# A change to a kernel

A Trainium2 kernel in Tile. Each change is traced through the code before it is run; then its result is given, and at the end why.

## The inputs

From the reference program:

~~~python
D_MODEL = 1024
BATCH = 1
SEQ = 512
DEPTH = 1
MEM_LEN = 256
HG_HEADS = 4
HG_DK = 128
HG_DV = 128
HG_WIDTH = HG_HEADS * HG_DV
HG_CHUNK = 64
SG_GROUPS = 4
SG_DIM = 128
SG_WIDTH = SG_GROUPS * SG_DIM
SG_CHUNK = 128
MIX_WIDTH = HG_WIDTH + SG_WIDTH
IN_WIDTH = 4 * HG_WIDTH + 2 * SG_WIDTH
X_HEADS = 4
X_HEAD_DIM = D_MODEL // X_HEADS
D_FF = 2816
ALPHA = (2.0 * DEPTH) ** 0.25
BETA = (8.0 * DEPTH) ** -0.25
LN_EPS = 1e-5
GRID_W = 64
CTX_LEN = 256
D_BRANCH = D_MODEL // 2
NA_HEAD_DIM = 64
NA_HEADS = D_BRANCH // NA_HEAD_DIM
WIN_ROWS = 8
WIN_COLS = 16
Q_COLS = 16
BAND_COLS = min(Q_COLS + WIN_COLS, GRID_W)
SHORT_CONV_W = 3
CONF_CONV_W = 31
N_BRANCH = 3
EPS = 1e-6
NEG_INF = -1e30
A_Q = 0 * D_BRANCH
A_K = 1 * D_BRANCH
A_V = 2 * D_BRANCH
A_Z = 3 * D_BRANCH
B_B = 4 * D_BRANCH
B_C = 5 * D_BRANCH
B_V = 6 * D_BRANCH
B_Z = 7 * D_BRANCH
C_GLU = 8 * D_BRANCH
C_Z = 10 * D_BRANCH
GATES = 11 * D_BRANCH
D_IN = GATES + N_BRANCH * D_MODEL
_drawn_inputs = setup_inputs
def setup_inputs(seed=0):
    out = dict(first_inputs(seed))
    for name, value in second_inputs(seed + 1).items():
        if name != "x":
            out[name + "_2"] = value
    return out
def setup_inputs(seed=0):
    import zlib
    import numpy as np
    out = dict(_drawn_inputs(seed))
    spreads = {}
    factors = {'ln1_b': 3.6,
     'hg_norm_g': 3.753,
     'sg_ln_g': 5.224,
     'sg_ln_b': 8.0,
     'sg_b_s': 3.923,
     'ln2_b': 4.285,
     'mem_ln_g': 8.0,
     'mem_ln_b': 8.0,
     'ln3_b': 4.113,
     'ln4_b': 4.294,
     'ctx_2': 3.162,
     'q_norm_g_2': 8.0,
     'k_norm_g_2': 8.0,
     'rpb_2': 41.192,
     'conv_conf_b_2': 8.0,
     'ln_conf_g_2': 6.695,
     'ln_conf_b_2': 26.2}
    for name, (base, spread) in spreads.items():
        noise = np.random.default_rng([zlib.crc32(name.encode()), seed]).standard_normal(out[name].shape)
        drawn = base * np.exp(spread * noise) if base else spread * noise
        out[name] = __import__('jax').numpy.asarray(drawn.astype(out[name].dtype))
    for name, factor in factors.items():
        out[name] = (out[name] * factor).astype(out[name].dtype)
    return out
~~~

## The kernel

This version passes the check below. Parts that the changes do not touch are left out, as marked.

~~~python
from contextlib import ExitStack
import numpy as np
import concourse.bass as bass
import concourse.tile as tile
from concourse import mybir
F32 = mybir.dt.float32
F32R = mybir.dt.float32r
I32 = mybir.dt.int32
U8 = mybir.dt.uint8
AF = mybir.ActivationFunctionType
ALU = mybir.AluOpType
AX = mybir.AxisListType
PSUM = bass.MemoryType.PSUM
P = 128
T = 512
NT = 4
D = 1024
KD = 8
FF = 2816
KF = 22
ALPHA = 2.0 ** 0.25
LN_EPS = 1e-5
EPS2 = 1e-6
NEG = -1e30
COLS = [
    ("lb0", 4), ("lb1", 4), ("hgn", 1), ("qn", 1), ("kn", 1), ("cs", 12), ("cw", 124),
    ("cb", 4), ("lcg", 4), ("lcb", 4), ("ng", 8), ("c", 16), ("ba", 24),
]
COL = {}
# ... lines 30 to 33 left out
NCOL = _o
def weight_order():
    o = [("wgu1", f, i) for f in range(1, KF) for i in range(2)]
    half = lambda name, nk: [(name, n, c) for n in range(2) for c in range(nk // 2)]
    four = lambda name: [(name, c) for c in range(4)]
    o += half("wd1", KF) + four("w_v")
    o += [("w_in_f", m) for m in (4, 5, 6, 7, 0, 1, 2, 3)] + four("w_iv") + [("w_in_f", m) for m in range(8, 16)]
    o += [("xa_k", m) for m in range(KD)] + half("w_out", KD)
    o += [("xa_v", n, c) for n in range(2) for c in range(4)] + [("xa_q", m) for m in range(KD)] + half("xa_o", KD)
    o += [("wgu2", f, i) for f in range(KF) for i in range(2)] + half("wd2", KF)
    o += four("w2_k") + four("w2_v")
    o += [("w2_glu", m) for m in range(8)] + [("w2_b", m) for m in range(16)]
    def gates(b):
        r = []
        for j in range(KD):
            r.append(("w2_gate" + b, j))
            if j % 2 == 0:
                r.append(("w2_out" + b, j // 2))
        return r
    o += gates("b") + [("w2_cz", m) for m in range(4)] + four("w2_v") + four("w2_k") + four("w2_q")
    o += [("w2_az", m) for m in range(4)] + gates("c")
    o += [("w2_gatea", 0)]
    for j in range(KD):
        o += [("w2_gatea", j + 1)] if j + 1 < KD else []
        o += [("w2_outa", j // 2)] if j % 2 == 0 else []
    return o + half("w_o", KD)
def program(tc, io, tap=None, stage=99):
    nc = tc.nc
    V, S, G, TE, SY = nc.vector, nc.scalar, nc.gpsimd, nc.tensor, nc.sync
    with ExitStack() as es:
        pool = lambda name, bufs, **kw: es.enter_context(tc.tile_pool(name=name, bufs=bufs, **kw))
        cst = pool("cst", 1)
        wr = pool("wr", 4)
        ws = pool("ws", 4)
        a8 = pool("a8", 18)
        tp = pool("tp", 5)
        sm = pool("sm", 4)
        pa = pool("pa", 4, space=PSUM)
        pb = pool("pb", 4, space=PSUM)
        cnt = [0]
        def nm(s):
            cnt[0] += 1
            return f"{s}{cnt[0]}"
        def slot(dt=F32, shape=(P, 4, T)):
            return a8.tile(list(shape), dt, tag="a8", name=nm("a"))
        def tmp(w=T, dt=F32):
            return tp.tile([P, w], dt, tag="t", name=nm("t"))
        def small(w, tag="s"):
            return sm.tile([P, w], F32, tag=f"{tag}{w}", name=nm("s"))
        def bankA():
            return pa.tile([P, T], F32, tag="A", name=nm("pA"))
        def bankB():
            return pb.tile([P, T], F32, tag="B", name=nm("pB"))
        f32 = lambda ap: ap.bitcast(F32)
        blk = lambda ap, i: ap[:, i * P:(i + 1) * P]
        quad = lambda ap: ap.rearrange("p (j t) -> p j t", j=4)
        active = []
        def spawn(gen):
            if next(gen, active) is not active:
                active.append(gen)
        def tick():
            for g in list(active):
                if next(g, active) is active:
                    active.remove(g)
        def drain():
            while active:
                tick()
        def split(src, hi, lo):
            S.copy(out=hi, in_=src)
            V.tensor_sub(out=lo, in0=src, in1=f32(hi))
        def chunk(src):
            raw = wr.tile([P, 1024], F32, tag="wr", name=nm("wr"))
            SY.dma_start(out=raw, in_=src)
            hi = ws.tile([P, 1024], F32R, tag="wh", name=nm("wh"))
            lo = ws.tile([P, 1024], F32R, tag="wl", name=nm("wl"))
            split(raw, hi, lo)
            return hi, lo
        order = weight_order()
        ready = []
        used = [0]
        AHEAD = 1
        def use(name, *idx):
            i = used[0]
            assert order[i] == (name, *idx), (order[i], name, idx)
            used[0] += 1
            while len(ready) < min(len(order), i + 1 + AHEAD):
                n, *ix = order[len(ready)]
                ready.append(chunk(io[n][tuple(ix)]))
            w = ready[i]
            ready[i] = None
            return w
        def mm3(ps, lh, ll, rh, rl, first, last):
            TE.matmul(ps, lh, rh, start=first, stop=False)
            TE.matmul(ps, lh, rl, start=False, stop=False)
            TE.matmul(ps, ll, rh, start=False, stop=last)
        class Pair:
            def __init__(self, n, w=T):
                self.n = n
                self.per = 4 * T // w
                m = -(-n // self.per)
                self.h = [slot(F32R, (P, self.per, w)) for _ in range(m)]
                self.l = [slot(F32R, (P, self.per, w)) for _ in range(m)]
            def hi(self, k):
                return self.h[k // self.per][:, k % self.per]
            def lo(self, k):
                return self.l[k // self.per][:, k % self.per]
        class Order:
            def __init__(self, x, order):
                self.x, self.order = x, order
            def hi(self, k):
                return self.x.hi(self.order[k])
            def lo(self, k):
                return self.x.lo(self.order[k])
        def feat(ps, w, x, n=KD, w0=0):
            h, l = w
            for k in range(n):
                c = slice(w0 + k * P, w0 + (k + 1) * P)
                mm3(ps, h[:, c], l[:, c], x.hi(k), x.lo(k), k == 0, k == n - 1)
                if k % 4 == 3:
                    tick()
        def feat_halves(pss, wcs, x):
            for i in range(2):
                c = slice(i * T // 2, (i + 1) * T // 2)
                if i == 1:
                    drain()
                for ps, (h, l) in zip(pss, wcs):
                    for k in range(KD):
                        mm3(ps[:, c], blk(h, k), blk(l, k), x.hi(k)[:, c], x.lo(k)[:, c], k == 0, k == KD - 1)
                    tick()
        def tok(ps, w, j, x, k, t, first, last):
            h, l = w
            c = slice(j * T, (j + 1) * T)
            s = slice(t * P, (t + 1) * P)
            mm3(ps, x.hi(k)[:, s], x.lo(k)[:, s], h[:, c], l[:, c], first, last)
        def tok_proj(name, idx, x, evac, nt=NT, bank=bankA):
            wcs = [use(name, *idx, c) for c in range(4)]
            for t in range(nt):
                ps = bank()
                for k in range(KD):
                    tok(ps, wcs[k // 2], k % 2, x, k, t, k == 0, k == KD - 1)
                    if k % 4 == 3:
                        if k == KD - 1:
                            evac(t, ps)
                        tick()
        def keep(dst):
            return lambda t, ps: S.copy(out=dst[:, t], in_=ps)
        def rstd(var, eps, n=1, scale=1.0):
            w, y, t = small(n), small(n), small(n)
            V.tensor_scalar(out=w, in0=var, scalar1=float(0.5 * scale), scalar2=float(0.5 * eps), op0=ALU.mult, op1=ALU.add)
            V.tensor_scalar(out=y.bitcast(I32), in0=w.bitcast(I32), scalar1=1, scalar2=None, op0=ALU.logical_shift_right)
            V.tensor_scalar(out=y.bitcast(I32), in0=y.bitcast(I32), scalar1=-1.0, scalar2=float(1597463007 - (1 << 22) - (1 << 31)), op0=ALU.mult, op1=ALU.add)
            for _ in range(3):
                if n == 1:
                    V.scalar_tensor_tensor(out=t, in0=y, scalar=w, in1=y, op0=ALU.mult, op1=ALU.mult)
                else:
                    V.tensor_mul(out=t, in0=y, in1=y)
                    V.tensor_mul(out=t, in0=t, in1=w)
                V.scalar_tensor_tensor(out=y, in0=t, scalar=1.5, in1=y, op0=ALU.subtract, op1=ALU.mult)
            return y
        def mean_var(parts):
            st = sm.tile([P, len(parts), 6], F32, tag=f"st{len(parts)}", name=nm("st"))
            for i, p in enumerate(parts):
                V.bn_stats(out=st[:, i], in_=p)
            mv = small(2, "mv")
            V.bn_aggr(out=mv, in_=st)
            return mv
        col = cst.tile([P, NCOL], F32, name="col")
        cc = lambda n, i=0, w=1: col[:, COL[n][0] + i:COL[n][0] + i + w]
        ident = cst.tile([P, P], F32, name="ident")
        masks = cst.tile([P, 6, P], U8, name="masks")
        ones = cst.tile([P, P], F32, name="ones")
        neg = cst.tile([P, 3, 32], F32, name="neg")
        lbt = cst.tile([P, 5, 4], F32, name="lbt")
        cs = cst.tile([P, 16], F32, name="cs")
        adaT = cst.tile([P, 24, 2], F32, name="adaT")
        modA = cst.tile([P, 2, KD], F32, name="modA")
        cwh = cst.tile([P, COL["cw"][1]], F32, name="cwh")
        def rows(*names):
            r = slot(F32, (P, 2, D))
            for i, n in enumerate(names):
                G.dma_start(out=r[:, i], in_=io[n].partition_broadcast(P))
            return r
        r01, r23 = slot(F32, (P, 2, D)), slot(F32, (P, 2, D))
        R = [r01[:, 0], r01[:, 1], r23[:, 0], r23[:, 1]]
        stats = {}
        def half_stats(t, n, r):
            if n == 0:
                stats[t] = sm.tile([P, 2, 6], F32, tag="stR", name=nm("st"))
            V.bn_stats(out=stats[t][:, n], in_=r)
        def normalise(r, st, eps, gb):
            mv = small(2, "mv")
            V.bn_aggr(out=mv, in_=st)
            rs = rstd(mv[:, 1:2], eps)
            V.scalar_tensor_tensor(out=r, in0=r, scalar=mv[:, 0:1], in1=gb[:, 0], op0=ALU.subtract, op1=ALU.mult)
            V.scalar_tensor_tensor(out=r, in0=r, scalar=rs, in1=gb[:, 1], op0=ALU.mult, op1=ALU.add)
        def to_feat(xs, x, t, scale=None, bias=None, bank=bankA):
            s = slice(t * P, (t + 1) * P)
            for half in range(2):
                ps = bank()
                for j in range(4):
                    TE.transpose(blk(ps, j), blk(xs, half * 4 + j), ident)
                if x.per == 4:
                    oh, ol = x.h[half][:, :, s], x.l[half][:, :, s]
                else:
                    oh, ol = x.h[0][:, half * 4:half * 4 + 4, s], x.l[0][:, half * 4:half * 4 + 4, s]
                if scale is None:
                    split(quad(ps), oh, ol)
                else:
                    raw = tmp()
                    for j in range(4):
                        k = half * 4 + j
                        S.activation(out=blk(raw, j), in_=blk(ps, j), func=AF.Identity, scale=scale(k), bias=bias(k))
                    split(quad(raw), oh, ol)
        def residual_norm(name, eps):
            gb = rows(name + "_g", name + "_b")
            box = []
            def finish(t):
                normalise(R[t], stats[t], eps, gb)
                yield
                yield
                if not box:
                    box.append(Pair(KD))
                to_feat(R[t], box[0], t)
            return box, finish
        def add_to(scale):
            def evac(t, n, ps):
                r = R[t][:, n * T:(n + 1) * T]
                V.scalar_tensor_tensor(out=r, in0=ps, scalar=scale, in1=r, op0=ALU.mult, op1=ALU.add)
                half_stats(t, n, r)
            return evac
        def down(name, x, nk, evac, finish=None, between=None):
            nch = nk // 2
            last = 3
            for n in range(2):
                bank = bankA if n == 0 else bankB
                pss = [bank() for _ in range(NT)]
                outer = nch if n == 0 else nch - last
                for c in range(outer):
                    wc = use(name, n, c)
                    for t in range(NT):
                        for j in range(2):
                            k = 2 * c + j
                            tok(pss[t], wc, j, x, k, t, k == 0, k == nk - 1)
                        if t % 2:
                            tick()
                if n == 0:
                    for t in range(NT):
                        evac(t, n, pss[t])
                    if between:
                        between()
                else:
                    wcs = [use(name, n, c) for c in range(outer, nch)]
                    for t in range(NT):
                        for i, wc in enumerate(wcs):
                            for j in range(2):
                                k = 2 * (outer + i) + j
                                tok(pss[t], wc, j, x, k, t, k == 0, k == nk - 1)
                        tick()
                        evac(t, n, pss[t])
                        if finish:
                            spawn(finish(t))
        def ffn(i, x, norm, first, inject=None, between=None):
            gs = [(slot(F32R), slot(F32R)) for _ in range(5)]
            gx = slot(F32R)
            class GP:
                def hi(self, k):
                    return gs[k // 4][0][:, k % 4] if k < 20 else gx[:, k - 20]
                def lo(self, k):
                    return gs[k // 4][1][:, k % 4] if k < 20 else gx[:, k - 18]
            g = GP()
            def act(f, pg, pu):
                s = tmp()
                S.activation(out=s, in_=pg, func=AF.Silu)
                V.tensor_mul(out=s, in0=s, in1=pu)
                split(s, g.hi(f), g.lo(f))
            for f in range(first(x, act), KF):
                pg, pu = bankA(), bankA()
                feat(pg, use("wgu" + i, f, 0), x)
                feat(pu, use("wgu" + i, f, 1), x)
                act(f, pg, pu)
                if inject:
                    inject(f)
            box, finish = norm()
            down("wd" + i, g, KF, add_to(0.5 / ALPHA), finish, between)
            return box
        def load_start(x, act):
            xr = [slot(F32), slot(F32)]
            wt = [[], []]
            for half in range(2):
                for i in range(2):
                    raw = wr.tile([P, T], F32, tag="wr", name=nm("w0"))
                    SY.dma_start(out=raw, in_=io["wgu1"][0, i, :, half * T:(half + 1) * T])
                    if half == 0:
                        wt[i] = [ws.tile([P, 1024], F32R, tag=g, name=nm(g)) for g in ("wh", "wl")]
                    c = slice(half * T, (half + 1) * T)
                    split(raw, wt[i][0][:, c], wt[i][1][:, c])
                for k in range(4 * half, 4 * half + 4):
                    raw = xr[half][:, k % 4]
                    SY.dma_start(out=raw, in_=io["xT"][k])
                    split(raw, x.hi(k), x.lo(k))
            pss = [bankA() for _ in range(2)]
            for k in range(KD):
                for ps, (h, l) in zip(pss, wt):
                    mm3(ps, blk(h, k), blk(l, k), x.hi(k), x.lo(k), k == 0, k == KD - 1)
            act(0, *pss)
            return 1
        def halves_start(x, act):
# ... lines 341 to 344 left out
            return 2
        oml, lb = lbt[:, 3], lbt[:, 4]
        def load_rest(f):
            if f == 4:
                for n, dst in (("cols", col), ("ident", ident), ("neg", neg)):
# ... lines 350 to 368 left out
        acc = {}
        def conditioning(n, half):
            w = slot()
            SY.dma_start(out=w.rearrange("p (c j) n -> p c (j n)", c=2), in_=io["w_ada"][n, 2 * half:2 * half + 2].rearrange("c p f -> p c f"))
# ... lines 373 to 396 left out
        def dump():
            drain()
            for t in range(NT):
                SY.dma_start(out=io["out"][t * P:(t + 1) * P], in_=R[t])
        EPS1 = LN_EPS / ALPHA ** 2
        box = ffn("1", Pair(KD), lambda: residual_norm("ln1", EPS1), load_start, load_rest)
        if stage == 1:
            return dump()
        tick()
        x1 = box[0]
# ... lines 407 to 410 left out
        G.dma_start(out=wst, in_=io["sg_wT"])
        tri = tmp(P)
        G.dma_start(out=tri, in_=io["tri"])
        V.tensor_mul(out=wst, in0=wst, in1=tri[:, None, :].to_broadcast([P, 4, P]))
        mraw = slot(F32, (P, 6, P))
        G.dma_start(out=mraw, in_=io["masks"])
        G.tensor_copy(out=masks, in_=mraw)
        vs = slot()
        def sg_norm(t, ps):
            vt = vs[:, t]
            S.activation(out=vt, in_=ps, func=AF.Gelu_apprx_tanh)
# ... lines 422 to 433 left out
        tok_proj("w_v", (), x1, sg_norm)
        FA, KA, QA, VA, GA = (slot() for _ in range(5))
        done = []
        def recur(g):
            two = lambda a: a[:, 2 * g:2 * g + 2].rearrange("p h t -> p (h t)")
            F, K, Q = two(FA), two(KA), two(QA)
            W = 2 * T
# ... lines 441 to 534 left out
            for e in range(2):
# ... lines 536 to 538 left out
                S.activation(out=QA[:, 2 * g + e], in_=pt, func=AF.Identity, scale=cc("hgn"))
        def both():
            yield from recur(0)
            yield from recur(1)
# ... lines 543 to 548 left out
        for h in range(4):
            S.activation(out=FA[:, h], in_=FA[:, h], func=AF.Ln, scale=oml[:, h:h + 1], bias=lb[:, h:h + 1])
        def raw_proj(dst, m0, g):
            ps = bankA()
            feat(ps, use("w_in_f", m0 + g), x1)
            S.copy(out=dst[:, g], in_=ps)
# ... lines 555 to 559 left out
        tok_proj("w_iv", (), x1, keep(VA))
# ... lines 561 to 565 left out
        mx = Pair(KD, 256)
        def memory(t):
            m = wr.tile([P, D], F32, tag="wr", name=nm("mem"))
            G.dma_start(out=m, in_=io["mem"][t * P:(t + 1) * P])
            st = sm.tile([P, 2, 6], F32, tag="stR", name=nm("st"))
            for n in range(2):
                V.bn_stats(out=st[:, n], in_=m[:, n * T:(n + 1) * T])
            normalise(m, st, LN_EPS, mgb)
            yield
            to_feat(m, mx, t, bank=bankB)
        mgb = rows("mem_ln_g", "mem_ln_b")
# ... lines 577 to 603 left out
        box, finish = residual_norm("ln2", EPS1)
        down("w_out", Order(xo, (0, 1, 4, 5, 6, 7, 2, 3)), KD, add_to(1.0 / ALPHA), finish)
        if stage == 2:
            return dump()
        vm = [slot(F32R, (P, 2, D)) for _ in range(2)]
        for n in range(2):
            tok_proj("xa_v", (n,), mx, lambda t, ps: split(ps, vm[0][:, t, n * T:(n + 1) * T], vm[1][:, t, n * T:(n + 1) * T]), nt=2)
        drain()
        x2 = box[0]
        qx = Pair(KD)
        ox = Pair(KD)
        def attend(h):
            ph = slot(F32, (P, 4, 256))
            for u in range(2):
                ps = bankB()
                for t in (2 * u, 2 * u + 1):
                    s = slice(t * P, (t + 1) * P)
                    o = ps[:, (t % 2) * 256:(t % 2 + 1) * 256]
                    for j in range(2):
                        k = 2 * h + j
                        mm3(o, qx.hi(k)[:, s], qx.lo(k)[:, s], kx.hi(k), kx.lo(k), j == 0, j == 1)
                    mxs, sums = small(1), small(1)
                    V.tensor_reduce(out=mxs, in_=o, axis=AX.X, op=ALU.max)
                    V.tensor_scalar(out=mxs, in0=mxs, scalar1=-1.0 / 16.0, scalar2=None, op0=ALU.mult)
                    p = ph[:, t]
                    S.activation(out=p, in_=o, func=AF.Exp, scale=1.0 / 16.0, bias=mxs, accum_out=sums)
                    V.reciprocal(out=sums, in_=sums)
                    V.tensor_scalar(out=p, in0=p, scalar1=sums, scalar2=None, op0=ALU.mult)
                yield
            yield
            pT = Pair(2, T)
            for j in range(2):
                ps = bankB()
                for t in range(NT):
                    TE.transpose(blk(ps, t), ph[:, t, j * P:(j + 1) * P], ident)
                split(ps, pT.hi(j), pT.lo(j))
            yield
            for d in range(2):
                ps = bankB()
                c = slice(h * 256 + d * P, h * 256 + (d + 1) * P)
                for j in range(2):
                    mm3(ps, vm[0][:, j, c], vm[1][:, j, c], pT.hi(j), pT.lo(j), j == 0, j == 1)
                split(ps, ox.hi(2 * h + d), ox.lo(2 * h + d))
        for h in range(4):
            for d in range(2):
                ps = bankA()
                feat(ps, use("xa_q", 2 * h + d), x2)
                split(ps, qx.hi(2 * h + d), qx.lo(2 * h + d))
                if d == 0 and h:
                    spawn(attend(h - 1))
# ... lines 654 to 656 left out
        box, finish = residual_norm("ln3", EPS1)
        down("xa_o", ox, KD, add_to(1.0 / ALPHA), finish)
        if stage == 3:
            return dump()
        x3 = box[0]
        x4d = io["x4"]
        cx = []
        def normed(r, xs, pair, t, which, wait, bank):
            ss = small(2)
            for n in range(2):
                S.activation(out=tmp(), in_=r[:, n * T:(n + 1) * T], func=AF.Square, accum_out=ss[:, n:n + 1])
            s = small(1)
            V.tensor_add(out=s, in0=ss[:, 0:1], in1=ss[:, 1:2])
            rs = rstd(s, EPS2, scale=1.0 / D)
            V.tensor_scalar(out=xs, in0=r, scalar1=rs, scalar2=None, op0=ALU.mult)
            for _ in range(wait):
                yield
            to_feat(xs, pair(), t, lambda k: modA[:, which, k:k + 1], lambda k: adaT[:, k, which:which + 1], bank)
        def one(box, *args):
            def get():
                if not box:
                    box.append(Pair(*args))
                return box[0]
            return get
        def context():
            for t in range(2):
                c = wr.tile([P, D], F32, tag="wr", name=nm("ct"))
                G.dma_start(out=c, in_=io["ctx"][t * P:(t + 1) * P])
                spawn(normed(c, c, one(cx, KD, 256), t, 1, 3, bankA))
        def norm4():
            gb = rows("ln4_g", "ln4_b")
            box = []
            def finish(t):
                normalise(R[t], stats[t], EPS1, gb)
                SY.dma_start(out=x4d[t * P:(t + 1) * P], in_=R[t])
                yield from normed(R[t], R[t], one(box, KD), t, 0, 4, bankB)
            return box, finish
        box = ffn("2", x3, norm4, halves_start, None, context)
        if stage == 4:
            return dump()
        cx = cx[0]
        def head_norm(ps, dst):
            sq = tmp()
            S.activation(out=sq, in_=ps, func=AF.Square)
            ss = small(8)
            V.tensor_reduce(out=ss, in_=sq.rearrange("p (h d) -> p h d", d=64), axis=AX.X, op=ALU.add)
            rs = rstd(ss, EPS2, n=8, scale=1.0 / 64)
            V.tensor_mul(out=dst.rearrange("p (h d) -> p h d", d=64), in0=ps.rearrange("p (h d) -> p h d", d=64),
                         in1=rs[:, :, None].to_broadcast([P, 8, 64]))
        def normed_T(gain, extra, dst, by_column=False):
            def chain(t, ps):
                n = tmp()
                head_norm(ps, n)
                yield
                yield
                pt = bankB()
                for j in range(4):
                    o = blk(pt, j)
                    if by_column:
                        o = o.rearrange("p (c r i) -> p r c i", c=4, r=2)
                    TE.transpose(o, blk(n, j), ident)
                if by_column:
                    o = dst.rearrange("p j (c s) -> p j c s", c=4)[:, :, :, t * 32:(t + 1) * 32]
                    i = pt.rearrange("p (j c s) -> p j c s", j=4, c=4)
                else:
                    o, i = dst[:, :, t * P:(t + 1) * P], quad(pt)
                V.tensor_scalar(out=o, in0=i, scalar1=cc(gain), scalar2=extra, op0=ALU.mult, op1=ALU.mult)
            return lambda t, ps: spawn(chain(t, ps))
        kv = slot(F32, (P, 2, D))
        kc = kv[:, 0].rearrange("p (j t) -> p j t", j=4)
        vc = kv[:, 1].rearrange("p (j t) -> p j t", j=2)
        tok_proj("w2_k", (), cx, normed_T("kn", 1.0, kc), nt=2)
        tok_proj("w2_v", (), cx, keep(vc), nt=2)
        drain()
        x4 = box[0]
        def proj(name, i=0):
            ps = bankA()
            feat(ps, use("w2_" + name, i), x4)
            return ps
# ... lines 736 to 744 left out
                V.tensor_scalar(out=u[:, j], in0=cin[:, j], scalar1=w(15), scalar2=cc("cb", j), op0=ALU.mult, op1=ALU.add)
# ... lines 746 to 775 left out
        M = [slot(), slot()]
# ... lines 777 to 802 left out
        def conf_norm():
            for t in range(NT):
                ps = bankB()
                for j in range(4):
                    TE.transpose(blk(ps, j), u[:, j, t * P:(t + 1) * P], ident)
                mv = mean_var([ps])
                rs = rstd(mv[:, 1:2], EPS2)
                V.tensor_scalar(out=un[:, t], in0=ps, scalar1=mv[:, 0:1], scalar2=rs, op0=ALU.subtract, op1=ALU.mult)
                yield
            yield
            for j in range(4):
                ps = bankB()
                for t in range(NT):
                    TE.transpose(blk(ps, t), un[:, t, j * P:(j + 1) * P], ident)
                s = tmp()
                S.activation(out=s, in_=ps, func=AF.Silu, scale=cc("lcg", j), bias=cc("lcb", j))
                V.tensor_mul(out=s, in0=s, in1=cz[:, j])
                split(s, yc.hi(j), yc.lo(j))
                yield
        spawn(conf_norm())
        vn = slot()
        tok_proj("w2_v", (), x4, keep(vn))
        vb = [slot(), slot()]
        BAND = (0, 8, 24, 32)
        for cb in range(4):
            dst = vb[cb // 2]
            for i in range(4):
                p0 = (i % 2) * 64 + BAND[cb]
                o = (cb % 2) * 2
                G.dma_start(out=dst[i * 32:(i + 1) * 32, o:o + 2], in_=vn[p0:p0 + 32, i // 2:4:2])
        def load_bias(pr):
            b = slot(F32, (P, 3, 2, 256))
            for r in range(8):
                G.dma_start(out=b[r * 16:(r + 1) * 16].rearrange("p k h s -> p (k h) s"), in_=io["rpb"][pr, :, :, (7 - r) * 32:(15 - r) * 32])
            for k in range(3):
                o = b[:, k].rearrange("p h (r j) -> p (h r) j", j=32)
                V.tensor_tensor(out=o, in0=o, in1=neg[:, k, None, :].to_broadcast([P, 16, 32]), op=ALU.add)
            return b
        kT, qT = slot(), slot()
        tok_proj("w2_k", (), x4, normed_T("kn", 1.0, kT))
        tok_proj("w2_q", (), x4, normed_T("qn", 0.125, qT, by_column=True))
# ... lines 844 to 846 left out
        bias, po = {}, {}
        def neighbours(pr, cb):
            kind = 0 if cb == 0 else 2 if cb == 3 else 1
            if cb == 0:
# ... lines 851 to 912 left out
        for half in range(2):
# ... lines 914 to 920 left out
        X = [r01[:, 0], r01[:, 1], r23[:, 0], r23[:, 1]]
# ... lines 922 to 931 left out
def host_arrays(inp):
# ... lines 933 to 947 left out
    fcol = lambda v: np.ascontiguousarray(v.reshape(-1, P).T)
    cols = {
        "lb0": fcol(a["hg_lb_logits"][0]), "lb1": fcol(a["hg_lb_logits"][1]), "hgn": fcol(a["hg_norm_g"]),
        "qn": fcol(np.concatenate([a["q_norm_g_2"][0]] * 2)), "kn": fcol(np.concatenate([a["k_norm_g_2"][0]] * 2)),
        "cs": fcol(a["conv_short_w_2"][0]), "cw": fcol(a["conv_conf_w_2"][0]), "cb": fcol(a["conv_conf_b_2"]),
        "lcg": fcol(a["ln_conf_g_2"]), "lcb": fcol(a["ln_conf_b_2"]), "ng": fcol(a["norm_g_2"]),
        "c": np.concatenate([fcol(a["c_2"]), fcol(a["c_ctx_2"])], axis=1),
# ... lines 955 to 1000 left out
    f["cols"] = np.ascontiguousarray(np.concatenate([cols[n] for n, _ in COLS], axis=1))
    f["ident"] = np.eye(P, dtype=np.float32)
    return f
def kernel(**inputs):
# ... lines 1005 to 1008 left out
    io, arrays = {}, {}
    for name, arr in f.items():
        arr = np.ascontiguousarray(arr)
        arrays[f"in_{name}"] = arr
        io[name] = nc.dram_tensor(f"in_{name}", arr.shape, mybir.dt.from_np(arr.dtype), kind="ExternalInput").ap()
    io["x4"] = nc.dram_tensor("x4", (T, D), F32, kind="Internal").ap()
    io["out"] = nc.dram_tensor("out_0_dram", (T, D), F32, kind="ExternalOutput").ap()
# ... lines 1016 to 1020 left out
~~~

## The check

Each version is built for the chip and then run in the instruction-level simulator with its race detector on. The run must end, and the outputs must be finite and agree with the reference within bounds. A version can fail by a data race, a semaphore race, a deadlock, NaN or inf, wrong values, a read of memory that it has not written, or a refusal by the build. The simulator fills memory that was never written with NaN and refuses most reads of bytes that still belong to an earlier tile. Tile gives a tile its slot at its first write; tiles of one tag take their slots in the order in which the code first writes them, while other ready work may be reordered; a deadlock over slots is found when the kernel is built. The race detector takes semaphore waits and drains, with what follows from them, as order. Queue order serves between TensorE's matmuls and transposes, except in the row-tile case below; on another engine it does not order a compute instruction's write after an earlier compute instruction's read, whatever the distance. It also counts as data races, when nothing orders them, two engines on one PSUM bank and 32-partition quadrant, reads included; two matmuls from different row tiles of one tiling mode into one bank and quadrant; and two Pool instructions in which different Q7 cores both read or both write the same 16 partitions, the cores being counted from each operand's start partition. A wait on an engine's compute instruction covers its earlier compute instructions. Most reads of SBUF or PSUM bytes last written under another tensor's name are refused, padding included.

## Change 1, to the kernel above

~~~diff
--- before.py
+++ after.py
@@ -25,6 +25,7 @@
 COLS = [
     ("lb0", 4), ("lb1", 4), ("hgn", 1), ("qn", 1), ("kn", 1), ("cs", 12), ("cw", 124),
     ("cb", 4), ("lcg", 4), ("lcb", 4), ("ng", 8), ("c", 16), ("ba", 24),
+    ("ln1_g", 8), ("ln1_b", 8), ("ln2_g", 8), ("ln2_b", 8), ("ln3_g", 8), ("ln3_b", 8), ("mem_ln_g", 8), ("mem_ln_b", 8),
 ]
 COL = {}
 _o = 0
@@ -41,7 +42,7 @@
     o += [("xa_k", m) for m in range(KD)] + half("w_out", KD)
     o += [("xa_v", n, c) for n in range(2) for c in range(4)] + [("xa_q", m) for m in range(KD)] + half("xa_o", KD)
     o += [("wgu2", f, i) for f in range(KF) for i in range(2)] + half("wd2", KF)
-    o += four("w2_k") + four("w2_v")
+    o += four("w2_v") + four("w2_k")
     o += [("w2_glu", m) for m in range(8)] + [("w2_b", m) for m in range(16)]
     def gates(b):
         r = []
@@ -50,7 +51,7 @@
             if j % 2 == 0:
                 r.append(("w2_out" + b, j // 2))
         return r
-    o += gates("b") + [("w2_cz", m) for m in range(4)] + four("w2_v") + four("w2_k") + four("w2_q")
+    o += gates("b") + [("w2_cz", m) for m in range(4)] + four("w2_q")
     o += [("w2_az", m) for m in range(4)] + gates("c")
     o += [("w2_gatea", 0)]
     for j in range(KD):
@@ -151,30 +152,32 @@
                 mm3(ps, h[:, c], l[:, c], x.hi(k), x.lo(k), k == 0, k == n - 1)
                 if k % 4 == 3:
                     tick()
-        def feat_halves(pss, wcs, x):
+        def feat_halves(pss, wcs, normed):
             for i in range(2):
                 c = slice(i * T // 2, (i + 1) * T // 2)
-                if i == 1:
-                    drain()
+                x = normed.need(2 * i, 2 * i + 1)
                 for ps, (h, l) in zip(pss, wcs):
                     for k in range(KD):
                         mm3(ps[:, c], blk(h, k), blk(l, k), x.hi(k)[:, c], x.lo(k)[:, c], k == 0, k == KD - 1)
-                    tick()
+                        if k % 4 == 3:
+                            tick()
         def tok(ps, w, j, x, k, t, first, last):
             h, l = w
             c = slice(j * T, (j + 1) * T)
             s = slice(t * P, (t + 1) * P)
             mm3(ps, x.hi(k)[:, s], x.lo(k)[:, s], h[:, c], l[:, c], first, last)
-        def tok_proj(name, idx, x, evac, nt=NT, bank=bankA):
+        def tok_proj(name, idx, *parts, every=4):
             wcs = [use(name, *idx, c) for c in range(4)]
-            for t in range(nt):
-                ps = bank()
-                for k in range(KD):
-                    tok(ps, wcs[k // 2], k % 2, x, k, t, k == 0, k == KD - 1)
-                    if k % 4 == 3:
+            for x, evac, nt in parts:
+                for t in range(nt):
+                    xt = x.need(t) if isinstance(x, Normed) else x
+                    ps = bankA()
+                    for k in range(KD):
+                        tok(ps, wcs[k // 2], k % 2, xt, k, t, k == 0, k == KD - 1)
                         if k == KD - 1:
                             evac(t, ps)
-                        tick()
+                        if (k + 1) % every == 0:
+                            tick()
         def keep(dst):
             return lambda t, ps: S.copy(out=dst[:, t], in_=ps)
         def rstd(var, eps, n=1, scale=1.0):
@@ -190,6 +193,17 @@
                     V.tensor_mul(out=t, in0=t, in1=w)
                 V.scalar_tensor_tensor(out=y, in0=t, scalar=1.5, in1=y, op0=ALU.subtract, op1=ALU.mult)
             return y
+        def rstd_start(var, eps, scale=1.0):
+            w, r, y = small(1), small(1), small(1)
+            V.tensor_scalar(out=w, in0=var, scalar1=float(-0.5 * scale), scalar2=float(-0.5 * eps), op0=ALU.mult, op1=ALU.add)
+            V.reciprocal(out=r, in_=w)
+            S.activation(out=y, in_=r, func=AF.Sqrt, scale=-0.5)
+            return w, y
+        def rstd_end(w, y):
+            t, z = small(1), small(1)
+            V.scalar_tensor_tensor(out=t, in0=y, scalar=w, in1=y, op0=ALU.mult, op1=ALU.mult)
+            V.scalar_tensor_tensor(out=z, in0=t, scalar=1.5, in1=y, op0=ALU.add, op1=ALU.mult)
+            return z
         def mean_var(parts):
             st = sm.tile([P, len(parts), 6], F32, tag=f"st{len(parts)}", name=nm("st"))
             for i, p in enumerate(parts):
@@ -220,41 +234,53 @@
             if n == 0:
                 stats[t] = sm.tile([P, 2, 6], F32, tag="stR", name=nm("st"))
             V.bn_stats(out=stats[t][:, n], in_=r)
-        def normalise(r, st, eps, gb):
-            mv = small(2, "mv")
-            V.bn_aggr(out=mv, in_=st)
-            rs = rstd(mv[:, 1:2], eps)
-            V.scalar_tensor_tensor(out=r, in0=r, scalar=mv[:, 0:1], in1=gb[:, 0], op0=ALU.subtract, op1=ALU.mult)
-            V.scalar_tensor_tensor(out=r, in0=r, scalar=rs, in1=gb[:, 1], op0=ALU.mult, op1=ALU.add)
-        def to_feat(xs, x, t, scale=None, bias=None, bank=bankA):
+        def to_feat(xs, x, t, scale, bias, bank=bankA):
             s = slice(t * P, (t + 1) * P)
             for half in range(2):
                 ps = bank()
                 for j in range(4):
                     TE.transpose(blk(ps, j), blk(xs, half * 4 + j), ident)
-                if x.per == 4:
-                    oh, ol = x.h[half][:, :, s], x.l[half][:, :, s]
-                else:
-                    oh, ol = x.h[0][:, half * 4:half * 4 + 4, s], x.l[0][:, half * 4:half * 4 + 4, s]
-                if scale is None:
-                    split(quad(ps), oh, ol)
-                else:
-                    raw = tmp()
-                    for j in range(4):
-                        k = half * 4 + j
-                        S.activation(out=blk(raw, j), in_=blk(ps, j), func=AF.Identity, scale=scale(k), bias=bias(k))
-                    split(quad(raw), oh, ol)
+                hs = x.h[half] if x.per == 4 else x.h[0][:, half * 4:half * 4 + 4]
+                ls = x.l[half] if x.per == 4 else x.l[0][:, half * 4:half * 4 + 4]
+                raw = tmp()
+                for j in range(4):
+                    k = half * 4 + j
+                    S.activation(out=blk(raw, j), in_=blk(ps, j), func=AF.Identity, scale=scale(k), bias=bias(k))
+                S.copy(out=hs[:, :, s], in_=quad(raw))
+                yield
+                V.tensor_sub(out=ls[:, :, s], in0=quad(raw), in1=f32(hs[:, :, s]))
+        class Normed:
+            def __init__(self):
+                self.x, self.done = None, set()
+            def pair(self):
+                if self.x is None:
+                    self.x = Pair(KD)
+                return self.x
+            def need(self, *ts):
+                while not self.done.issuperset(ts):
+                    tick()
+                return self.x
         def residual_norm(name, eps):
             gb = rows(name + "_g", name + "_b")
-            box = []
+            out = Normed()
+            g, b = (lambda k: cc(name + "_g", k)), (lambda k: cc(name + "_b", k))
             def finish(t):
-                normalise(R[t], stats[t], eps, gb)
-                yield
-                yield
-                if not box:
-                    box.append(Pair(KD))
-                to_feat(R[t], box[0], t)
-            return box, finish
+                mv = small(2, "mv")
+                V.bn_aggr(out=mv, in_=stats[t])
+                w, y = rstd_start(mv[:, 1:2], eps)
+                yield
+                V.tensor_scalar(out=R[t], in0=R[t], scalar1=mv[:, 0:1], scalar2=rstd_end(w, y), op0=ALU.subtract, op1=ALU.mult)
+                yield
+                yield from to_feat(R[t], out.pair(), t, g, b)
+                out.done.add(t)
+            def affine():
+                for t in range(NT):
+                    V.tensor_mul(out=R[t], in0=R[t], in1=gb[:, 0])
+                    yield
+                    V.tensor_add(out=R[t], in0=R[t], in1=gb[:, 1])
+                    yield
+            out.affine = affine
+            return out, finish
         def add_to(scale):
             def evac(t, n, ps):
                 r = R[t][:, n * T:(n + 1) * T]
@@ -288,7 +314,7 @@
                             for j in range(2):
                                 k = 2 * (outer + i) + j
                                 tok(pss[t], wc, j, x, k, t, k == 0, k == nk - 1)
-                        tick()
+                            tick()
                         evac(t, n, pss[t])
                         if finish:
                             spawn(finish(t))
@@ -307,15 +333,16 @@
                 V.tensor_mul(out=s, in0=s, in1=pu)
                 split(s, g.hi(f), g.lo(f))
             for f in range(first(x, act), KF):
+                x = x.x if isinstance(x, Normed) else x
                 pg, pu = bankA(), bankA()
                 feat(pg, use("wgu" + i, f, 0), x)
                 feat(pu, use("wgu" + i, f, 1), x)
                 act(f, pg, pu)
                 if inject:
                     inject(f)
-            box, finish = norm()
+            normed, finish = norm()
             down("wd" + i, g, KF, add_to(0.5 / ALPHA), finish, between)
-            return box
+            return normed
         def load_start(x, act):
             xr = [slot(F32), slot(F32)]
             wt = [[], []]
@@ -342,6 +369,7 @@
             feat_halves(pss, [use("wgu2", f, i) for f in range(2) for i in range(2)], x)
             for f in range(2):
                 act(f, pss[2 * f], pss[2 * f + 1])
+            spawn(x.affine())
             return 2
         oml, lb = lbt[:, 3], lbt[:, 4]
         def load_rest(f):
@@ -399,11 +427,11 @@
             for t in range(NT):
                 SY.dma_start(out=io["out"][t * P:(t + 1) * P], in_=R[t])
         EPS1 = LN_EPS / ALPHA ** 2
-        box = ffn("1", Pair(KD), lambda: residual_norm("ln1", EPS1), load_start, load_rest)
+        x1 = ffn("1", Pair(KD), lambda: residual_norm("ln1", EPS1), load_start, load_rest)
         if stage == 1:
+            x1.need(0, 1, 2, 3)
+            spawn(x1.affine())
             return dump()
-        tick()
-        x1 = box[0]
         sgw = slot()
         for i, n in enumerate(("sg_ln_g", "sg_ln_b", "sg_b_s")):
             G.dma_start(out=sgw[:, i], in_=io[n].partition_broadcast(P))
@@ -431,7 +459,9 @@
                 V.tensor_scalar(out=c, in0=c, scalar1=mv[:, 2 * g:2 * g + 1], scalar2=rs[:, g:g + 1], op0=ALU.subtract, op1=ALU.mult)
             V.tensor_mul(out=vt, in0=vt, in1=sgw[:, 0])
             V.tensor_add(out=vt, in0=vt, in1=sgw[:, 1])
-        tok_proj("w_v", (), x1, sg_norm)
+        tok_proj("w_v", (), (x1, sg_norm, NT), every=2)
+        spawn(x1.affine())
+        x1 = x1.x
         FA, KA, QA, VA, GA = (slot() for _ in range(5))
         done = []
         def recur(g):
@@ -557,7 +587,7 @@
             raw_proj(QA, 0, h)
             if h == 1:
                 spawn(both())
-        tok_proj("w_iv", (), x1, keep(VA))
+        tok_proj("w_iv", (), (x1, keep(VA), NT))
         done.append("values")
         for g in range(4):
             raw_proj(us, 8, g)
@@ -570,10 +600,11 @@
             st = sm.tile([P, 2, 6], F32, tag="stR", name=nm("st"))
             for n in range(2):
                 V.bn_stats(out=st[:, n], in_=m[:, n * T:(n + 1) * T])
-            normalise(m, st, LN_EPS, mgb)
-            yield
-            to_feat(m, mx, t, bank=bankB)
-        mgb = rows("mem_ln_g", "mem_ln_b")
+            mv = small(2, "mv")
+            V.bn_aggr(out=mv, in_=st)
+            V.tensor_scalar(out=m, in0=m, scalar1=mv[:, 0:1], scalar2=rstd(mv[:, 1:2], LN_EPS), op0=ALU.subtract, op1=ALU.mult)
+            yield
+            yield from to_feat(m, mx, t, lambda k: cc("mem_ln_g", k), lambda k: cc("mem_ln_b", k), bankB)
         for t in range(2):
             spawn(memory(t))
         drain()
@@ -601,15 +632,15 @@
             feat(ps[:, :256], use("xa_k", m), mx)
             split(ps[:, :256], kx.hi(m), kx.lo(m))
         drain()
-        box, finish = residual_norm("ln2", EPS1)
+        x2, finish = residual_norm("ln2", EPS1)
         down("w_out", Order(xo, (0, 1, 4, 5, 6, 7, 2, 3)), KD, add_to(1.0 / ALPHA), finish)
         if stage == 2:
+            x2.need(0, 1, 2, 3)
+            spawn(x2.affine())
             return dump()
         vm = [slot(F32R, (P, 2, D)) for _ in range(2)]
         for n in range(2):
-            tok_proj("xa_v", (n,), mx, lambda t, ps: split(ps, vm[0][:, t, n * T:(n + 1) * T], vm[1][:, t, n * T:(n + 1) * T]), nt=2)
-        drain()
-        x2 = box[0]
+            tok_proj("xa_v", (n,), (mx, lambda t, ps: split(ps, vm[0][:, t, n * T:(n + 1) * T], vm[1][:, t, n * T:(n + 1) * T]), 2), every=2)
         qx = Pair(KD)
         ox = Pair(KD)
         def attend(h):
@@ -644,57 +675,69 @@
                 for j in range(2):
                     mm3(ps, vm[0][:, j, c], vm[1][:, j, c], pT.hi(j), pT.lo(j), j == 0, j == 1)
                 split(ps, ox.hi(2 * h + d), ox.lo(2 * h + d))
-        for h in range(4):
-            for d in range(2):
-                ps = bankA()
-                feat(ps, use("xa_q", 2 * h + d), x2)
-                split(ps, qx.hi(2 * h + d), qx.lo(2 * h + d))
-                if d == 0 and h:
-                    spawn(attend(h - 1))
+        def split_q(m, ps):
+            split(ps, qx.hi(m), qx.lo(m))
+        pss = [bankA() for _ in range(4)]
+        feat_halves(pss, [use("xa_q", m) for m in range(4)], x2)
+        for m in range(4):
+            split_q(m, pss[m])
+        spawn(x2.affine())
+        x2 = x2.x
+        spawn(attend(0))
+        for m in range(4, KD):
+            ps = bankA()
+            feat(ps, use("xa_q", m), x2)
+            split_q(m, ps)
+            if m % 2 == 0:
+                spawn(attend(m // 2 - 1))
         tick()
         spawn(attend(3))
         drain()
-        box, finish = residual_norm("ln3", EPS1)
+        x3, finish = residual_norm("ln3", EPS1)
         down("xa_o", ox, KD, add_to(1.0 / ALPHA), finish)
         if stage == 3:
+            x3.need(0, 1, 2, 3)
+            spawn(x3.affine())
             return dump()
-        x3 = box[0]
         x4d = io["x4"]
-        cx = []
-        def normed(r, xs, pair, t, which, wait, bank):
+        def normed(r, pair, t, which, bank):
             ss = small(2)
             for n in range(2):
                 S.activation(out=tmp(), in_=r[:, n * T:(n + 1) * T], func=AF.Square, accum_out=ss[:, n:n + 1])
+            yield
             s = small(1)
             V.tensor_add(out=s, in0=ss[:, 0:1], in1=ss[:, 1:2])
-            rs = rstd(s, EPS2, scale=1.0 / D)
-            V.tensor_scalar(out=xs, in0=r, scalar1=rs, scalar2=None, op0=ALU.mult)
-            for _ in range(wait):
-                yield
-            to_feat(xs, pair(), t, lambda k: modA[:, which, k:k + 1], lambda k: adaT[:, k, which:which + 1], bank)
-        def one(box, *args):
-            def get():
-                if not box:
-                    box.append(Pair(*args))
-                return box[0]
-            return get
+            w, y = rstd_start(s, EPS2, 1.0 / D)
+            yield
+            V.tensor_scalar(out=r, in0=r, scalar1=rstd_end(w, y), scalar2=None, op0=ALU.mult)
+            yield
+            yield from to_feat(r, pair(), t, lambda k: modA[:, which, k:k + 1], lambda k: adaT[:, k, which:which + 1], bank)
         def context():
+            def chain(t, c):
+                yield from normed(c, lambda: cx, t, 1, bankA)
             for t in range(2):
                 c = wr.tile([P, D], F32, tag="wr", name=nm("ct"))
                 G.dma_start(out=c, in_=io["ctx"][t * P:(t + 1) * P])
-                spawn(normed(c, c, one(cx, KD, 256), t, 1, 3, bankA))
+                spawn(chain(t, c))
         def norm4():
             gb = rows("ln4_g", "ln4_b")
-            box = []
+            out = Normed()
             def finish(t):
-                normalise(R[t], stats[t], EPS1, gb)
-                SY.dma_start(out=x4d[t * P:(t + 1) * P], in_=R[t])
-                yield from normed(R[t], R[t], one(box, KD), t, 0, 4, bankB)
-            return box, finish
-        box = ffn("2", x3, norm4, halves_start, None, context)
+                r = R[t]
+                mv = small(2, "mv")
+                V.bn_aggr(out=mv, in_=stats[t])
+                w, y = rstd_start(mv[:, 1:2], EPS1)
+                V.scalar_tensor_tensor(out=r, in0=r, scalar=mv[:, 0:1], in1=gb[:, 0], op0=ALU.subtract, op1=ALU.mult)
+                yield
+                V.scalar_tensor_tensor(out=r, in0=r, scalar=rstd_end(w, y), in1=gb[:, 1], op0=ALU.mult, op1=ALU.add)
+                SY.dma_start(out=x4d[t * P:(t + 1) * P], in_=r)
+                yield from normed(r, out.pair, t, 0, bankB)
+                out.done.add(t)
+            return out, finish
+        cx = Pair(KD, 256)
+        x4 = ffn("2", x3, norm4, halves_start, None, context)
         if stage == 4:
             return dump()
-        cx = cx[0]
         def head_norm(ps, dst):
             sq = tmp()
             S.activation(out=sq, in_=ps, func=AF.Square)
@@ -725,10 +768,18 @@
         kv = slot(F32, (P, 2, D))
         kc = kv[:, 0].rearrange("p (j t) -> p j t", j=4)
         vc = kv[:, 1].rearrange("p (j t) -> p j t", j=2)
-        tok_proj("w2_k", (), cx, normed_T("kn", 1.0, kc), nt=2)
-        tok_proj("w2_v", (), cx, keep(vc), nt=2)
-        drain()
-        x4 = box[0]
+        vn, kT = slot(), slot()
+        tok_proj("w2_v", (), (cx, keep(vc), 2), (x4, keep(vn), NT), every=2)
+        x4 = x4.x
+        vb = [slot(), slot()]
+        BAND = (0, 8, 24, 32)
+        for cb in range(4):
+            dst = vb[cb // 2]
+            for i in range(4):
+                p0 = (i % 2) * 64 + BAND[cb]
+                o = (cb % 2) * 2
+                G.dma_start(out=dst[i * 32:(i + 1) * 32, o:o + 2], in_=vn[p0:p0 + 32, i // 2:4:2])
+        tok_proj("w2_k", (), (cx, normed_T("kn", 1.0, kc), 2), (x4, normed_T("kn", 1.0, kT), NT))
         def proj(name, i=0):
             ps = bankA()
             feat(ps, use("w2_" + name, i), x4)
@@ -820,16 +871,6 @@
                 split(s, yc.hi(j), yc.lo(j))
                 yield
         spawn(conf_norm())
-        vn = slot()
-        tok_proj("w2_v", (), x4, keep(vn))
-        vb = [slot(), slot()]
-        BAND = (0, 8, 24, 32)
-        for cb in range(4):
-            dst = vb[cb // 2]
-            for i in range(4):
-                p0 = (i % 2) * 64 + BAND[cb]
-                o = (cb % 2) * 2
-                G.dma_start(out=dst[i * 32:(i + 1) * 32, o:o + 2], in_=vn[p0:p0 + 32, i // 2:4:2])
         def load_bias(pr):
             b = slot(F32, (P, 3, 2, 256))
             for r in range(8):
@@ -838,9 +879,8 @@
                 o = b[:, k].rearrange("p h (r j) -> p (h r) j", j=32)
                 V.tensor_tensor(out=o, in0=o, in1=neg[:, k, None, :].to_broadcast([P, 16, 32]), op=ALU.add)
             return b
-        kT, qT = slot(), slot()
-        tok_proj("w2_k", (), x4, normed_T("kn", 1.0, kT))
-        tok_proj("w2_q", (), x4, normed_T("qn", 0.125, qT, by_column=True))
+        qT = slot()
+        tok_proj("w2_q", (), (x4, normed_T("qn", 0.125, qT, by_column=True), NT))
         az = slot()
         ya = Pair(4)
         grid = lambda ap: ap.rearrange("p (r c) -> p r c", c=64)
@@ -998,6 +1038,8 @@
         neg[:, n] = np.where((kcol >= cs) & (kcol < cs + 16), 0.0, NEG)
     f["neg"] = neg
     cols["ba"] = fcol(a["b_ada_2"])
+    for n, _ in COLS[13:]:
+        cols[n] = fcol(a[n])
     f["cols"] = np.ascontiguousarray(np.concatenate([cols[n] for n, _ in COLS], axis=1))
     f["ident"] = np.eye(P, dtype=np.float32)
     return f
~~~

### Trace

1. The hunks in the diff's order.
- `COLS` gains eight 8-wide entries, so `col` widens by 64 fp32.
- `weight_order` moves `w2_v` and `w2_k` ahead of `w2_glu`, and each is loaded once.
- `feat_halves` takes a `Normed` and calls `need`. `tok_proj` takes parts and `every`.
- `rstd_start` and `rstd_end` are new, with `small(1)` tiles of pool `sm`, tag `s1`.
- `normalise` goes, and `to_feat` becomes a generator (tags `A` or `B`, `t`). `Normed` is new.
- `residual_norm` splits off `affine`, which holds the `gb` slot of `a8` longer.
- `down` ticks once per chunk in its last phase. `ffn` unwraps `Normed`, and `halves_start` spawns `affine`.
- `memory` uses column gains.
- `xa_q` uses four A banks through `feat_halves`.
- `normed`, `context` and `norm4` are rewritten with yields, and `cx` is allocated before `ffn("2", ...)`.
- `vn`, `kT` and `vb` move earlier. The host fills the new columns.

2. Columns and host. `for n, _ in COLS[13:]` starts after 13 entries: seven on the first line (`lb0` to `cw`) and six on the second (`cb` to `ba`). The new names match. `fcol` of 1024 values is 128x8, as `cc(name, k)` indexes it. This closes.

3. Arithmetic of the new rstd. With v = scale·var+eps, `w` = -0.5v, `r` = -2/v, and `y` = Sqrt(-0.5·r) = sqrt(1/v). Then `t` = y·w·y = -0.5·v·y², and `z` = (t+1.5)·y, which is one Newton step. The operands are SBUF fp32, legal for VectorE and ScalarE. The Trainium skill's page on ScalarE advises a VectorE reciprocal followed by a `Sqrt` ACTIVATE, which is this form. Values are sound.

4. Does `need` ever spin for ever? A `finish` chain takes four ticks after its spawn: scale, half 0, half 1, end. After `down("xa_o", ...)` (three held chunks, so three ticks per t), `finish(1)` is done, `finish(2)` lacks one tick and `finish(3)` four. `feat_halves` at i=0 calls `need(0, 1)`, which is satisfied. Its own ticks, two per `ps`, finish t=2 and t=3 by the end of the second `ps`. The pending transposes therefore come, in code order, before the third and fourth `ps` take banks. For `xa_q`, the two `xa_v` calls give 16 ticks first. For `w_v`, t=0 and t=1 give eight ticks. No starvation of tag `A` appears in the printed part. The bank choice in `halves_start` is left out.

5. `affine` against later reads of `R`. For x1 and x2, a `drain()` stands before the next residual_norm. For x3, eight ticks pass within a few of the 20 remaining f trips, before the evacuations of `wd2`. The residual is affine-complete when read.

6. `a8` slots around `xa_q`. Live are R 2, x2 4, kx 2, vm 2, gb 1 and qx 4, then ph 1 for each `attend` and pT 2, plus ox. The sum exceeds 18 around `pT` of head 0. But x2 is freed by the m=6 and m=7 projections, which need only A banks and weight tiles, and gb by `affine`; neither waits on a new `a8` tile. Ready work can pass the waiting write, so nothing certain sticks here.

7. Tag `s1` of pool `sm`, declared `sm = pool("sm", 4)` and not altered, has four slots. One chain alone writes first `w, r, y`, then, after a yield, `t, z`. `r` is free after the Sqrt. `w` and `y` live on to `rstd_end`, so at most `w, y, t, z` are live, which is four. In `down`, `finish(t+1)` is spawned after three ticks, and the first tick already runs `rstd_end` of `finish(t)`. The `residual_norm` chains do not overlap on `s1`.

8. In `norm4` the chain goes: segment 1 `w, r, y`; segment 2 `t, z` and the Squares (tag `s2`); segment 3 `s, w, r, y`; segment 4 `t, z`. Three ticks bring it to segment 4 before the next t spawns. No overlap among these four chains.

9. Does `context` overlap two chains? It runs as `between()` in `down("wd2", ...)` after the n=0 evacuations:
`for t in range(2): ... spawn(chain(t, c))`.
`spawn` runs each `normed` up to its first `yield`, after the Squares. Both chains are then in `active`. In n=1, c=0, the first `tick()` (at t=1) walks `list(active)`:
- chain 0: `s = small(1)`, the add, then `rstd_start`; first writes s0, w0, r0, y0, then `yield`;
- chain 1: likewise s1, w1, r1, y1, then `yield`.
Only the second `tick()` (t=3) reaches `rstd_end(w, y)` of chain 0: t0, z0; and then chain 1: t1, z1.

10. The four slots by hand, in that first-write order. s0, w0, r0 and y0 fill the four. s0 is released after w0 is computed and r0 after y0. s1 takes the slot of s0 and w1 that of r0. s1 is then released, r1 takes its slot, and y1 needs a fourth slot beside w0, y0, w1 and r1.
That is already one too many: when y1's Sqrt is to be written, w0, y0, w1 and r1 are all live. r1 is the input of that very Sqrt (`S.activation(out=y, in_=r, ...)`), so it cannot be released before it.

11. Can any of the four be freed otherwise? w0 is last read by t0's `scalar_tensor_tensor` and y0 by z0's, and t0 and z0 are first writes of the same tag that come after y1 in the code. w1 is read by t1, later still. r1 waits for y1 itself. Since tiles of one tag take slots in code order, t0 cannot pass y1. Even if y1 had a slot, t0 would face w0, y0, w1 and y1, all held by readers at or after t0.
The cycle is: y1 waits for a slot, the slot waits for t0 or z0, and those wait behind y1.

12. Do the two chains possibly run apart, or do other chains change the order? No wait or `drain()` stands between the two spawns, and each tick advances both. The `norm4` chains spawn only in the later part of n=1, and x3's `affine` is long finished. Both tiles carry tag `s1`: `small(w, tag="s")` makes `f"{tag}{w}"`, and `small(1)` gives "s1" for `s`, `w`, `r` and `y` alike. In the earlier version `rstd` ran with no yield inside, using three tiles, so one chain's set was over before the next chain's began. The new yield between `rstd_start` and `rstd_end` is what overlaps them.

13. Remaining places. `w2_v` and `w2_k` each hold four weight chunks through both parts, and their order agrees with the new `weight_order`. `vn` is filled for every t before its DMAs. `kT`, `vb` and `kv` now live through the convolution and gate sections, much of which is left out, so that slot total cannot be formed. It is not needed.

14. Weighing. The values and column indices close, and so do the `need` loops as far as printed. The `s1` cycle arises on every schedule, because only the code order of first writes and the readers decide it. It is met when slots are assigned, before any simulation. The forecast is a deadlock over slots, found at the build.

Verdict before the run: it deadlocks (chance of passing: 4 in 100).

### Result

The version deadlocked.

~~~text
DeadlockException: Deadlock detected!
Tile s1231_8248 (needed by I-8251, InstActivation from kernel.py::200) is waiting for a slot of tag 's1' of pool 'sm' (bufs=4); all of that tag's slots are held by s1225_8238, s1227_8240, s1229_8246, s1230_8247.
Tile wh1348_8813 (needed by I-8815, InstTensorCopy from kernel.py::103) is waiting for a slot of tag 'wh' of pool 'ws' (bufs=4); all of that tag's slots are held by wh1272_8546, wh1339_8795, wh1342_8801, wh1345_8807.
Tile wr1380_9069 (needed by I-9070, InstDMACopy from kernel.py::107) is waiting for a slot of tag 'wr' of pool 'wr' (bufs=4); all of that tag's slots are held by ct1209_8200, ct1213_8207, wr1347_8811, wr1377_9063.
If the tiles on a line above must be live at the same time, raise bufs= for their tag or give some of them another tag.
  line 1058, in kernel: with tile.TileContext(nc) as tc:
~~~

## Trying a fix

Steps 10 and 11 found it: `s1231_8248` is y1, and holders `s1225`, `s1227`, `s1229`, `s1230` are w0, y0, w1, r1. The `wh` and `wr` waits follow from the stuck context chains. Each chain must span its yield with two tiles; reusing them needs no extra space.

~~~diff
--- before.py
+++ after.py
@@ -195,14 +195,13 @@
             return y
         def rstd_start(var, eps, scale=1.0):
-            w, r, y = small(1), small(1), small(1)
+            w, y = small(1), small(1)
             V.tensor_scalar(out=w, in0=var, scalar1=float(-0.5 * scale), scalar2=float(-0.5 * eps), op0=ALU.mult, op1=ALU.add)
-            V.reciprocal(out=r, in_=w)
-            S.activation(out=y, in_=r, func=AF.Sqrt, scale=-0.5)
+            V.reciprocal(out=y, in_=w)
+            S.activation(out=y, in_=y, func=AF.Sqrt, scale=-0.5)
             return w, y
         def rstd_end(w, y):
-            t, z = small(1), small(1)
-            V.scalar_tensor_tensor(out=t, in0=y, scalar=w, in1=y, op0=ALU.mult, op1=ALU.mult)
-            V.scalar_tensor_tensor(out=z, in0=t, scalar=1.5, in1=y, op0=ALU.add, op1=ALU.mult)
-            return z
+            V.scalar_tensor_tensor(out=w, in0=w, scalar=y, in1=y, op0=ALU.mult, op1=ALU.mult)
+            V.scalar_tensor_tensor(out=y, in0=w, scalar=1.5, in1=y, op0=ALU.add, op1=ALU.mult)
+            return y
         def mean_var(parts):
             st = sm.tile([P, len(parts), 6], F32, tag=f"st{len(parts)}", name=nm("st"))
~~~

With two context chains open, `s1` holds w0, y0, w1 and briefly the second `s`, whose slot then serves y1. That is exactly four, and `rstd_end` asks for none. The product and Newton step keep their values, and every write in place has the same element as its input. SBUF use does not grow. The remaining risk is a deadlock over `a8` in the left-out convolution and gate sections, where `kT` and `vb` now live longer. Chance of passing: 72 in 100.

The patched version passed the check.

The run confirms that reuse within the two tiles ends the `s1` cycle, and that the `wh` and `wr` waits went with it; it also clears the forecast's `a8` risk. The patch cures the fault for the check; the patched version was not run on a chip. Both context chains still overlap. It leaves no spare slot across that yield: `w0, y0, w1, y1` fill all four.

## Why change 1 failed

Tiles of one tag are first written in code order, by the check's statement, so a slot that frees only after a later first write cannot serve an earlier one. Before the change, `normed` ran `s`, `rstd` and the scaling with no yield between them. One context chain's `s1` tiles were therefore finished with before the next chain's came.

On a chip. The build stops while the instructions are being ordered, so no program exists and nothing reaches a chip.

The trace in hindsight. The forecast was right. Steps 9 to 11 decided it.

Step 10: "y1 needs a fourth slot beside w0, y0, w1 and r1" is false: it needs a fifth, as four are held.

Step 1: "moves `w2_v` and `w2_k` ahead of `w2_glu`" is false: a pair already stood there. The change swaps that pair and drops the later one.

Step 7: "at most `w, y, t, z` are live, which is four" counts one too many: `w` is last read in writing `t`, so at most three must be live at once. Its conclusion stands.

Step 6 rests on the left-out `kx`, and step 13 leaves the `a8` total open. The patched version settles that `a8` does not deadlock with the change's longer-lived tiles; it does not give the total.

To carry over. When a change puts a yield between a helper that creates small tiles and the one that reads them, count the tiles of that tag live across all generators resumed by one tick. Compare that count with `bufs`, in first-write order.
